# A change to a kernel

A Trainium2 kernel in raw Bass. Each change is traced through the code before it is run; then its result is given, and at the end why.

## The inputs

From the reference program:

~~~python
D_MODEL = 1024
BATCH = 1
SEQ = 256
DEPTH = 1
MEM_LEN = 256
NORM_EPS = 1e-6
SSD_HEAD_DIM = 64
SSD_HEADS = D_MODEL // SSD_HEAD_DIM
SSD_INNER = SSD_HEADS * SSD_HEAD_DIM
SSD_GROUPS = 4
SSD_HEADS_PER_GROUP = SSD_HEADS // SSD_GROUPS
SSD_STATE = 128
SSD_CONV = 4
SSD_CHUNK = 128
SSD_CONV_CH = SSD_INNER + 2 * SSD_GROUPS * SSD_STATE
FOX_HEAD_DIM = 128
FOX_HEADS = D_MODEL // FOX_HEAD_DIM
FOX_INNER = FOX_HEADS * FOX_HEAD_DIM
Q_BLOCK = 128
N_BRANCH = 2
IN_SPLITS = (SSD_INNER, SSD_CONV_CH, SSD_HEADS, FOX_INNER, FOX_INNER, FOX_INNER, FOX_HEADS, N_BRANCH * D_MODEL)
IN_COLS = sum(IN_SPLITS)
X_HEADS = 4
X_HEAD_DIM = D_MODEL // X_HEADS
N_EXPERTS = 32
TOP_K = 4
D_EXPERT = D_MODEL
SWIGLU_ALPHA = 1.702
SWIGLU_LIMIT = 7.0
EXPERT_BLOCK = 128
kernel_name = 'hybrid_ssd_fox_moe_layer'
~~~

The reference program's inputs, by name, type and shape:

~~~text
x: float32 [1, 256, 1024]
mem: float32 [1, 256, 1024]
norm_mix_g: float32 [1, 1024]
w_in: float32 [1, 1024, 8216]
conv_w: float32 [1, 4, 2048]
conv_b: float32 [1, 2048]
dt_bias: float32 [1, 16]
a_log: float32 [1, 16]
d_skip: float32 [1, 16]
ssd_norm_g: float32 [1, 1024]
w_ssd_branch: float32 [1, 1024, 1024]
b_forget: float32 [1, 8]
w_fox_branch: float32 [1, 1024, 1024]
b_gates: float32 [1, 2, 1024]
w_out: float32 [1, 1024, 1024]
norm_cross_g: float32 [1, 1024]
norm_mem_g: float32 [1, 1024]
w_cross_q: float32 [1, 1024, 1024]
w_cross_kv: float32 [1, 1024, 2048]
w_cross_o: float32 [1, 1024, 1024]
norm_ffn_g: float32 [1, 1024]
w_router: float32 [1, 1024, 32]
b_router: float32 [1, 32]
w_expert_in: float32 [1, 32, 1024, 2048]
b_expert_in: float32 [1, 32, 2048]
w_expert_out: float32 [1, 32, 1024, 1024]
b_expert_out: float32 [1, 32, 1024]
norm_final_g: float32 [1024]
~~~

## The kernel

This version passes the check below. Parts that the changes do not touch are left out, as marked.

~~~python
from contextlib import ExitStack
import numpy as np
import concourse.bass as bass
from concourse import mybir
D = 1024
S = 256
P = 128
KT = D // P
TB = S // P
SSD_H, SSD_P = 16, 64
SSD_G = 4
FOX_H = 8
X_H, X_D = 4, 256
NE, TOPK = 32, 4
DE = 1024
SLOTS = 64
MAX_EXTRA = S // SLOTS - 1
MAX_ITEMS = NE + TOPK * S // SLOTS
NI = 64
CHUNKS = 6
SLOTS_W = 10
ROUND = 5
EPS = 1e-6
LIMIT, ALPHA = 7.0, 1.702
NO_SLOT = 4096.0
MASKED = -1e30
FOX_SCALE = 128 ** -0.5
X_SCALE = X_D ** -0.5
C_Z, C_XBC, C_DT, C_Q, C_K, C_V, C_F, C_G = 0, 1024, 3072, 3088, 4112, 5136, 6160, 6168
def layer_program(nc, x, mem, norm_mix_g, w_in, conv_w, conv_b, dt_bias, a_log, d_skip, ssd_norm_g,
                  w_ssd, b_forget, w_fox, b_gates, w_out, norm_cross_g, norm_mem_g, w_cq, w_ckv, w_co,
                  norm_ffn_g, w_router, b_router, w_ein, b_ein, w_eout, b_eout, norm_final_g, out):
    f32, f32r, i32, u32 = mybir.dt.float32, mybir.dt.float32r, mybir.dt.int32, mybir.dt.uint32
    ALU = mybir.AluOpType
    ACT = mybir.ActivationFunctionType
    AX = mybir.AxisListType
    units = []
    def add(name, w, col0, *numbers):
        for n in numbers:
            units.append((name, n, w[:, col0 + 256 * n:col0 + 256 * (n + 1)]))
    win = w_in[0]
    add("xbc", win, C_XBC, *range(8))
    add("z", win, C_Z, *range(4))
    add("q", win, C_Q, *range(4))
    add("k", win, C_K, *range(4))
    add("v", win, C_V, *range(4))
    add("gate", win, C_G, *range(8))
    add("ssd", w_ssd[0], 0, *range(4))
    add("fox", w_fox[0], 0, *range(4))
    add("ck", w_ckv[0], 0, 0)
    add("out", w_out[0], 0, *range(4))
    add("ck", w_ckv[0], 0, 1, 2, 3)
# ... lines 53 to 55 left out
    NU = len(units)
    ON_ACT = {"xbc", "z", "q", "gate", "cq"}
    BY_TOKEN = {"v", "cv"}
    def unit(name, n):
        return next(u for u, (a, b, _) in enumerate(units) if (a, b) == (name, n))
    def drained(u):
        act = units[u][0] in ON_ACT
        return act, sum((units[v][0] in ON_ACT) == act for v in range(u + 1))
    SPLIT = {"u": 0, "yssd": 4, "mu": 8, "merged": 12, "u2": 16}
    SSD_FILL = {}
    for h_, n_ in zip((0, 1, 3, 4, 5, 7, 8, 9, 11, 12, 13, 15), range(12)):
        SSD_FILL[h_] = (("q", "k", "v")[n_ // 4], n_ % 4)
    FOX_FILL = {h_: ("gate", h_ + 1) for h_ in range(1, 7)} | {7: ("ssd", 0), 8: ("ssd", 1)}
    PJ = 3
    with ExitStack() as ctx:
        def sb(name, shape, dt=f32):
            return ctx.enter_context(nc.sbuf_tensor(name, shape, dt))
        def sem(name):
            return ctx.enter_context(nc.semaphore(name))
        PAGE = 2048
        arena = sb("arena", [P, 25 * PAGE])
        arena_at = nc.sbuf_base - 4 * 25 * PAGE
        def page(n, count=PAGE, at=0):
            return arena[:, n * PAGE + at:n * PAGE + at + count]
        def tiles(ap, n):
            return ap.rearrange("p (c t) -> p c t", c=n)
        def rounded(name, first, shape):
            return nc.alloc_sbuf_tensor_at(name, shape, f32r, offset=arena_at + 4 * PAGE * first)
        xin = tiles(page(0), TB)
        memin = tiles(page(1), TB)
        xb = tiles(page(2, 16 * 260), 16)
        cbm = tiles(page(4, 1536, 64), SSD_G)
        PT = page(4, 384, 64)
        xc = tiles(page(5, 2 * PAGE), 16)
        zs = tiles(page(8), KT)
        xdt = tiles(page(9), TB)
        qT, kT, V = tiles(page(0), KT), tiles(page(1), KT), tiles(page(7), TB)
        dm = [page(2, 384, 384 * j) for j in range(4)]
        ytmp = [page(3, 256, 256 * j) for j in range(2)]
        gate = tiles(page(2, 2 * PAGE), 16)
        merged = tiles(page(5), KT)
        mtmp = tiles(page(0), KT)
        ft = [page(4, 384, 448 + 384 * j) for j in range(2)]
        negc = page(4, 384, 1216)
        kxT, Vx, qx = tiles(page(6), KT), tiles(page(7), TB), tiles(page(20), KT)
        xp = [page(21, 512, 512 * j) for j in range(2)]
        xPT = page(21, 512, 1024)
        w_raw = nc.alloc_sbuf_tensor_at("w_raw", [P, 2, KT, 256], f32, offset=arena_at + 4 * PAGE * 14)
        raw_w = [w_raw[:, j, :, :] for j in range(2)]
        w_hi = rounded("w_hi", 12, [P, 4, KT, P])
        w_lo = rounded("w_lo", 10, [P, 4, KT, P])
        splits = {}
        for name, first in (("A", 16), ("B", 18), ("C", 8)):
            splits[name] = [rounded(f"{name}_{part}", first + j, [P, KT, S]) for j, part in enumerate(("hi", "lo"))]
        A_, B_, C_ = splits["A"], splits["B"], splits["C"]
        muT = tiles(page(20), KT)
        sq = tiles(page(21), KT)
        xtok = tiles(page(21), TB)
        hT = tiles(page(22), KT)
        uT = tiles(page(23), KT)
        def w_at(at, n):
            return page(12, n, at)
        xgs, xgT, glu, sig, lin, actT, ys = (w_at(512 * j, 512) for j in range(7))
        sgT, sg = w_at(3584, 256), w_at(3840, 256)
        outsb = tiles(page(1), TB)
        late = page(24)
        fmask = late[:, 0:384]
        c_g = late[:, 384:512]
        late_at = arena_at + 4 * 24 * PAGE
        acT = [nc.alloc_sbuf_tensor_at(f"acT_{part}", [24, S], f32r, offset=late_at + 4 * at)
               for part, at in (("hi", 512), ("lo", 1792))]
        dfT = late[0:24, 1536:1792]
        wdf = late[:, 768:960].rearrange("p (k n) -> p k n", k=KT)
        prow = late[:, 1024:1152]
        prow2 = late[0:16, 1152:1280]
        raw, sp, af = (tiles(late[:, at:at + 48], TB) for at in (1280, 1328, 1376))
        dt = tiles(late[:, 1424:1456], TB)
        alog, dall = late[:, 1456:1472], late[:, 1472:1488]
        dsk, bdf = late[:, 1488:1496], late[:, 1496:1520]
        W_AT = (0, 2, 4, 6, 8, 10, 23, 18, 14, 16)
        prow3 = late[0:4, 1536:1792]
        b1raw = sb("b1raw", [P, 2, 512])
        b1p = sb("b1p", [P, 2, 512], f32r)
        gfin = b1raw[:, :, :].rearrange("p a b -> p (a b)")
        halves = sb("halves", [P, P])
        selb = sb("selb", [P, P], f32r)
        pe1x = sb("pe1x", [P, NI])
        ident = sb("ident", [P, P])
        ident_r = sb("ident_r", [24, 24], f32r)
        tri = sb("tri", [P, 384])
        c_d = sb("c_d", [P, P])
        c_s = sb("c_s", [P, P])
        eps = sb("eps", [P, 1])
        prm = sb("prm", [P, 144])
        brt = sb("brt", [P, NE])
        wrt = sb("wrt", [P, KT, NE])
        actok = sb("actok", [P, TB, 24])
        st = sb("st", [P, TB])
        gst = sb("gst", [P, TB, SSD_G])
        mx = sb("mx", [P, 2, 2])
        warm = st[:, 0:1]
        rsum = sb("rsum", [P, 2, 2])
        rinv = sb("rinv", [P, 2, 2])
        iota = sb("iota", [P, 2, NI])
        iotai = sb("iotai", [P, 2, NI], i32)
        islot = sb("islot", [P, 2, NI])
        ifurther = sb("ifurther", [NE, 2, NI])
        fulls = sb("fulls", [NE, MAX_EXTRA])
        rowi = sb("rowi", [P, 1], i32)
        rowf = sb("rowf", [P, 1])
        table_at = iter(range(0, PAGE, 64))
        def table(n, rows=P):
            at = [next(table_at) for _ in range(n)][0]
            return page(20, 64 * n, at)[0:rows, :]
        def by_block(ap):
            return ap.rearrange("p (b n) -> p b n", b=TB)
        lg, em, msk, gt, posm = (by_block(table(1)) for _ in range(5))
        chosen_at = table(4)
        chosen = chosen_at.rearrange("p (b k e) -> p b k e", b=TB, k=TOPK)
        posT, lgT = chosen_at[0:NE, :], table(4, NE)
        pe2, pb2 = table(1, NE), table(1, NE)
        table(1)
        b2 = page(20, 16 * 64)
        gtT, pe1 = table(4, NE), table(1, NE)
        ipos = by_block(table(2))
        igate = by_block(table(2))
        sel = table(2)
        v8 = sb("v8", [P, TB, 8])
        i8 = sb("i8", [P, TB, 8], u32)
        i8f = sb("i8f", [P, TB, 8])
        smal = sb("smal", [P, TB, 4])
        ec = sb("ec", [NE, 8])
        meta = sb("meta", [1, NI + 1], i32)
        ps = ctx.enter_context(nc.psum_tensor("ps", [P, 8, 512], f32))
        CW, CB, G_MIX, G_CROSS, G_MEM, G_FFN, G_SSD, B_GATE = 0, 64, 80, 88, 96, 104, 112, 120
        ld_xs = [sem("ld_x0"), sem("ld_x1")]
        ld_mem, ld_prm, ld_small = sem("ld_mem"), sem("ld_prm"), sem("ld_small")
        w_loaded = [sem("w_loaded0"), sem("w_loaded1")]
        w_hi_ready, w_lo_ready = sem("w_hi_ready"), sem("w_lo_ready")
        w_done = sem("w_done")
        a_hi_ready, a_lo_ready = sem("a_hi_ready"), sem("a_lo_ready")
        act_drained, dve_drained = sem("act_drained"), sem("dve_drained")
        consts, ld_skip, dsk_ready = sem("consts"), sem("ld_skip"), sem("dsk_ready")
        pool_chain, dve_chain, act_chain = sem("pool_chain"), sem("dve_chain"), sem("act_chain")
        prm_psum, prm_ready = sem("prm_psum"), sem("prm_ready")
        tr_psum, tr_copied, tr_squared = sem("tr_psum"), sem("tr_copied"), sem("tr_squared")
        squared = sem("squared")
        sq_summed = sem("sq_summed")
        ms_psum, ms_root, st_ready, ms_rows, normed, normed_tiles = (sem("ms_psum"), sem("ms_root"), sem("st_ready"),
                                                       sem("ms_rows"), sem("normed"), sem("normed_tiles"))
        df_psum, df_raw, df_soft, df_ready = sem("df_psum"), sem("df_raw"), sem("df_soft"), sem("df_ready")
        cum_psum, cum_ready = sem("cum_psum"), sem("cum_ready")
        conv_begun, conved, xc_ready = sem("conv_begun"), sem("conved"), sem("xc_ready")
        dft_psum, dft_ready = sem("dft_psum"), sem("dft_ready")
        xdt_psum, xdt_ready = sem("xdt_psum"), sem("xdt_ready")
        cb_psum, cb_ready = sem("cb_psum"), sem("cb_ready")
        sb_psum, s_diff, s_exp, s_mt, sy_psum = (sem("sb_psum"), sem("s_diff"), sem("s_exp"),
                                                 sem("s_mt"), sem("sy_psum"))
        y_read, gated, gsq = sem("y_read"), sem("gated"), sem("gsq")
        gms_psum, g_root, gst_ready, g_rows, y_normed = (sem("gms_psum"), sem("g_root"), sem("gst_ready"),
# ... lines 216 to 236 left out
        ld_g = sem("ld_g")
        e_loaded = [sem(f"e_loaded{s}") for s in range(SLOTS_W)]
        e_used = sem("e_used")
        sel_ready, sg_ready, selb_ready = sem("sel_ready"), sem("sg_ready"), sem("selb_ready")
        h_psum, glu_ready, sig_ready, act_ready = (sem("h_psum"), sem("glu_ready"),
# ... lines 242 to 248 left out
        acc_done, f_sq, f_root, out_ready, stored = (sem("acc_done"), sem("f_sq"), sem("f_root"),
                                                     sem("out_ready"), sem("stored"))
        def e_chunk(expert, s):
            if s < 4:
                return w_ein[0, expert, 256 * s:256 * (s + 1), :].rearrange("(p c) n -> p (c n)", c=2)
            return w_eout[0, expert, 512 * (s - 4):512 * (s - 3), :].rearrange("(p c) n -> p (c n)", c=4)
        def e_slot(b):
            return page(W_AT[b], 2 * PAGE)
        block = ctx.enter_context(nc.Block())
        @block.sync
        def _(sp_):
# ... lines 260 to 262 left out
            def load(u):
                if u >= 2:
                    sp_.wait_ge(w_lo_ready, 2 * (u - 1))
                sp_.dma_start(raw_w[u % 2], units[u][2].rearrange("(k p) n -> p k n", p=P)).then_inc(w_loaded[u % 2], 16)
            def piece(n, h):
                cols = slice(PAGE * h, PAGE * (h + 1))
                sp_.dma_start(e_slot(n)[:, cols], e_chunk(n // CHUNKS, n % CHUNKS)[:, cols]).then_inc(e_loaded[n], 16)
            load(0)
            load(1)
# ... lines 272 to 278 left out
            sp_.dma_start(dall[:, :], d_skip[0].partition_broadcast(P)).then_inc(ld_skip, 16)
            sp_.dma_start(wrt[:, :, :], w_router[0].rearrange("(k p) n -> p k n", p=P)).then_inc(ld_small, 16)
            for u in range(2, unit("out", 3)):
                load(u)
                if u < 6:
                    rows = slice(32 * (u - 2), 32 * (u - 1))
                    sp_.dma_start(b1raw[rows, :, :], b_ein[0].rearrange("e (b h j) -> e b h j", b=2, h=2)[:, :, (u - 2) // 2, :]).then_inc(ld_b1, 16)
            sp_.wait_ge(a_lo_ready, SPLIT["merged"] + 4)
            ahead = [(0, 0), (0, 1), (1, 0), (1, 1), (2, 0), (2, 1), (6, 0), (6, 1)]
            for u in range(unit("out", 3), unit("cv", 1)):
                load(u)
                if ahead:
                    if ahead[0] == (6, 0):
                        sp_.wait_ge(a_lo_ready, SPLIT["u2"] + 4)
                    piece(*ahead.pop(0))
            load(unit("cv", 1))
            sp_.wait_ge(w_done, 2 * unit("cq", 3) + 2)
            piece(4, 0)
            load(unit("cv", 2))
            piece(4, 1)
            for u in range(unit("cv", 3), unit("co", 2)):
                load(u)
            sp_.wait_ge(xo_psum, X_H)
            load(unit("co", 2))
            piece(3, 0)
            load(unit("co", 3))
            piece(3, 1)
            for h in range(2):
                piece(7, h)
            sp_.wait_ge(w_lo_ready, 2 * NU)
            for h in range(2):
                piece(8, h)
            sp_.wait_ge(w_done, 2 * NU)
            for n in (5, 9):
                for h in range(2):
                    piece(n, h)
            sp_.wait_ge(item_psum, 2)
            sp_.dma_start(b2[0:NE, :], b_eout[0]).then_inc(ld_b2, 16)
            def refill(n, r):
                at = r + SLOTS_W
                sp_.wait_ge(e_used, n + 2)
                sp_.dma_start(e_slot(r % SLOTS_W), e_chunk(n_expert(n, r) + at // CHUNKS, at % CHUNKS)).then_inc(e_loaded[r % SLOTS_W], 16)
            def n_expert(n, r):
                return (n - r) // CHUNKS if isinstance(n, int) else ROUND * turn_
            sp_.wait_ge(b1_ready, 2)
            sp_.dma_start(gfin, norm_final_g.partition_broadcast(P)).then_inc(ld_g, 16)
            PER = CHUNKS * ROUND
            TURNS = (CHUNKS * NE - SLOTS_W) // PER
            with sp_.Fori(0, TURNS) as turn_:
                for r in range(PER):
                    refill(PER * turn_ + r, r)
            for r in range(CHUNKS * NE - SLOTS_W - PER * TURNS):
                refill(PER * TURNS + r, r)
            sp_.wait_ge(meta_ready, 1)
            n_items = sp_.value_load(meta[0:1, NI:NI + 1], min_val=NE, max_val=MAX_ITEMS)
            with sp_.If(n_items > NE):
                with sp_.Fori(NE, n_items) as i:
                    e = sp_.value_load(meta[0:1, bass.ds(i, 1)], min_val=0, max_val=NE - 1)
                    for s in range(CHUNKS):
                        sp_.wait_ge(e_used, CHUNKS * i + (s - 4))
                        sp_.dma_start(e_slot(s + 2), e_chunk(e, s)).then_inc(e_loaded[s + 2], 16)
            for tb in range(TB):
                for half in range(2):
                    cols = slice(512 * half, 512 * (half + 1))
                    sp_.wait_ge(out_ready, 2 * tb + half + 1)
                    sp_.dma_start(out[0, tb * P:(tb + 1) * P, cols], outsb[:, tb, cols]).then_inc(stored, 16)
            sp_.wait_ge(stored, 16 * 2 * TB)
        @block.gpsimd
        def _(pool):
            done = [0]
            def link(ins):
                done[0] += 1
                ins.then_inc(pool_chain, 1)
                pool.wait_ge(pool_chain, done[0])
            nc.gpsimd.memset(ident[:, :], 0.0).then_inc(pool_chain, 1)
            nc.gpsimd.memset(tri[:, :], 1.0).then_inc(pool_chain, 1)
            nc.gpsimd.memset(fmask[:, :], 0.0).then_inc(pool_chain, 1)
            done[0] = 3
            pool.wait_ge(pool_chain, 3)
            nc.gpsimd.affine_select(out=ident[:, :], in_=ident[:, :], compare_op=ALU.not_equal, fill=1.0,
                                    base=0, pattern=[[-1, P]], channel_multiplier=1).then_inc(consts, 1)
            nc.gpsimd.memset(c_d[:, :], 1.0 / D).then_inc(consts, 1)
            nc.gpsimd.memset(eps[:, :], EPS).then_inc(consts, 1)
            for at in (0, 256):
                nc.gpsimd.affine_select(out=tri[:, at:at + P], in_=tri[:, at:at + P], compare_op=ALU.is_ge,
                                        fill=0.0, base=0, pattern=[[1, P]], channel_multiplier=-1).then_inc(consts, 1)
                nc.gpsimd.affine_select(out=fmask[:, at:at + P], in_=fmask[:, at:at + P], compare_op=ALU.is_ge,
                                        fill=MASKED, base=0, pattern=[[-1, P]], channel_multiplier=1).then_inc(consts, 1)
            nc.gpsimd.memset(c_g[:, :], 1.0 / 256).then_inc(consts, 1)
            nc.gpsimd.memset(c_s[:, :], -float(SLOTS)).then_inc(consts, 1)
            link(nc.gpsimd.iota(iotai[:, :, :], pattern=[[0, 2], [1, NI]], base=0, channel_multiplier=0))
# ... lines 370 to 375 left out
            for h in range(2):
                rows = slice(64 * h, 64 * (h + 1))
                link(nc.gpsimd.memset(halves[rows, rows], 1.0))
            nc.gpsimd.tensor_scalar(islot[:, :, :], iota[:, :, :], -NO_SLOT, None, ALU.add).then_inc(pool_chain, 1)
            for b in range(2):
# ... lines 381 to 386 left out
            for j in range(2):
                rows = slice(64 * j, 64 * (j + 1))
                nc.gpsimd.tensor_copy(dsk[rows, :], dall[rows, j:SSD_H:2]).then_inc(dsk_ready, 1)
                pool.wait_ge(dsk_ready, j + 1)
            pool.wait_ge(ld_small, 16 * 7)
            pool.wait_ge(prm_ready, 1)
            nc.gpsimd.tensor_tensor(wrt[:, :, :], wrt[:, :, :],
                                    prm[:, G_FFN:G_FFN + KT].unsqueeze(2).to_broadcast([P, KT, NE]),
                                    ALU.mult).then_inc(wrt_ready, 1)
# ... lines 396 to 408 left out
        def _(pe):
            mm = nc.tensor.matmul
            idn = ident[:, :]
            def transposes(src, n):
                for j in range(4):
                    if n:
                        pe.wait_ge(tr_copied, 4 * (n - 1) + j + 1)
                    elif j % 2 == 0:
                        pe.wait_ge(ld_xs[j // 2], 16)
                    for c in (2 * j, 2 * j + 1):
                        for tb in range(TB):
                            at = (c % 2) * S + tb * P
                            last = nc.tensor.transpose(ps[:, 4 + j, at:at + P], src[:, tb, c * P:(c + 1) * P], idn)
                    last.then_inc(tr_psum, 1)
            def mean_squares(squares, count, summed=0):
                for c in range(KT):
                    if summed and 1 <= c <= 5:
                        continue
                    if summed and c == 0:
                        pe.wait_ge(sq_summed, summed)
                    elif c % 2 == 0:
                        pe.wait_ge(squares, count + c // 2 + 1)
                    for tb in range(TB):
                        last = mm(ps[:, 3, 508 + tb:509 + tb], sq[:, c, tb * P:(tb + 1) * P], c_d[:, 0:1],
                                  start=(c == 0 and tb == 0), stop=(c == KT - 1), skip_group_check=True)
                last.then_inc(ms_psum, 1)
            def inverse_rows(n):
                pe.wait_ge(st_ready, n + 1)
                for tb in range(TB):
                    last = mm(ps[:, 3, tb * P:(tb + 1) * P], st[:, tb:tb + 1].to_broadcast([P, P]), idn,
                              start=True, stop=True)
                last.then_inc(ms_rows, 1)
            def project(name, n, act, ready=None, between=None):
                u = unit(name, n)
                a_hi, a_lo = act
                if u >= PJ:
                    on_act, count = drained(u - PJ)
                    pe.wait_ge(act_drained if on_act else dve_drained, count)
                def tile_ready(k):
                    if ready and k % ready[2] == 0:
                        pe.wait_ge(ready[0], ready[1] + k // ready[2] + 1)
                for j in range(2):
                    o = ps[:, u % PJ, j * 256:(j + 1) * 256]
                    if name in BY_TOKEN:
                        pe.wait_ge(w_lo_ready, 2 * u + 2)
                        slots, rows = slice(2 * (u % 2), 2 * (u % 2) + 2), slice(j * P, (j + 1) * P)
                        for k in range(KT):
                            wh, wl = w_hi[:, slots, k, :], w_lo[:, slots, k, :]
                            mm(o, a_hi[:, k, rows], wh, start=(k == 0), stop=False)
                            mm(o, a_hi[:, k, rows], wl, start=False, stop=False)
                            last = mm(o, a_lo[:, k, rows], wh, start=False, stop=(k == KT - 1))
                    else:
                        pe.wait_ge(w_lo_ready, 2 * u + j + 1)
                        s = (2 * u + j) % 4
# ... lines 463 to 468 left out
                        if j == 0:
                            last.then_inc(w_done, 1)
                            if between:
                                between()
                last.then_inc(w_done, 2 if name in BY_TOKEN else 1)
            pe.wait_ge(consts, 2)
            transposes(xin, 0)
# ... lines 476 to 529 left out
            def running_sum(bank, r):
                row = ident_r[0:24, r:r + 1].to_broadcast([24, P])
                mm(ps[:, bank, 0:S], row, acT[0][:, :], start=True, stop=False)
                return mm(ps[:, bank, 0:S], row, acT[1][:, :], start=False, stop=True)
            for h in range(SSD_H + 2):
                if h < SSD_H:
                    if h < 2:
                        pe.wait_ge(cb_ready, h + 1)
                    else:
                        pe.wait_ge(s_diff, 2 * (h - 1))
                    running_sum(4 + h % 2, h).then_inc(sb_psum, 1)
                if h in SSD_FILL:
                    project(*SSD_FILL[h], A_)
                if h >= 3 and h % 2 == 1:
                    c = (h - 3) // 2
                    if c < 2:
                        pe.wait_ge(cb_ready, SSD_G)
                    else:
                        pe.wait_ge(y_read, c - 1)
                    for keys in range(TB):
                        for y in (2 * c, 2 * c + 1):
# ... lines 551 to 554 left out
                            if keys == 0:
                                mm(o[:, 0:S], x_y, dm[y % 4][:, 0:S], start=True, stop=False)
                            else:
                                mm(o[:, P:S], x_y, dm[y % 4][:, S:384], start=False, stop=True).then_inc(sy_psum, 1)
            def scores(h):
                if h >= 1:
                    pe.wait_ge(f_score, 4 * h)
                running_sum(4, SSD_H + h)
                mm(ps[:, 6 + h % 2, 0:P], qT[:, h, 0:P], kT[:, h, 0:P], start=True, stop=True)
                mm(ps[:, 6 + h % 2, P:384], qT[:, h, P:S], kT[:, h, :], start=True, stop=True).then_inc(f_psum, 1)
            pe.wait_ge(s_diff, 2 * SSD_H)
            pe.wait_ge(y_read, 7)
            on_act, count = drained(unit("k", 3))
            pe.wait_ge(dve_drained, count)
            pe.wait_ge(act_drained, drained(unit("q", 3))[1])
            scores(0)
# ... lines 571 to 588 left out
            for h in range(1, FOX_H + 1):
                if FOX_FILL[h][0] == "gate":
                    project(*FOX_FILL[h], A_)
                else:
                    project(*FOX_FILL[h], B_, (a_lo_ready, SPLIT["yssd"], 2))
                if h == 1:
# ... lines 595 to 658 left out
            def logits(n):
                for c in (2 * n, 2 * n + 1):
                    last = mm(ps[0:NE, 0, 0:S], wrt[:, c, :], hT[:, c, :], start=(c == 0), stop=(c == KT - 1))
                return last
            def by_token(c):
                for tb in range(TB):
                    last = mm(ps[:, 4 + 2 * tb + c // 4, (c % 4) * P:(c % 4 + 1) * P],
                              hT[:, c, tb * P:(tb + 1) * P], idn, start=(c % 4 == 0), stop=False,
                              skip_group_check=True)
                    if c % 4 == 3:
                        last.then_inc(tok_psum, 1)
            def pair(n):
                pe.wait_ge(dve_drained, drained(unit("co", n))[1])
                if n == 1:
                    pe.wait_ge(wrt_ready, 1)
                    logits(0)
                if n >= 1:
                    logits(n)
                by_token(2 * n)
                by_token(2 * n + 1)
# ... lines 679 to 694 left out
            def keep_clock(bank, n):
                for _ in range(n):
                    mm(ps[:, bank, 0:S], idn, tri[:, 0:S], start=True, stop=True)
# ... lines 698 to 729 left out
            def gather(i1):
                pe.wait_ge(sel_ready, 2 * i1)
                for tb in range(TB):
                    for half in range(2):
                        last = mm(ps[64 * half:64 * (half + 1), 2, :], sel[:, 64 * tb:64 * (tb + 1)],
                                  xtok[:, tb, 512 * half:512 * (half + 1)], start=(tb == 0), stop=(tb == TB - 1))
                last.then_inc(xg_psum, 1)
            def gathered_transposes(i1):
                pe.wait_ge(xg_copied, i1)
                for m in range(4):
                    at = 256 * (m // 2)
                    last = nc.tensor.transpose(ps[:, 2, m * P:(m + 1) * P], xgs[:, at + m % 2:at + 256:2], idn)
                last.then_inc(xgt_psum, 1)
            def scatter(each=None):
                for tb in range(TB):
                    for half in range(2):
                        rows = slice(64 * half, 64 * (half + 1))
                        last = mm(ps[:, 4 + 2 * tb + half, :], sgT[rows, tb * P:(tb + 1) * P], ys[rows, :],
                                  start=False, stop=bool(each), skip_group_check=True)
                    if each:
                        last.then_inc(each, 1)
                return last
            def bias(b):
                mm(ps[:, b, :], selb[:, :], b1p[:, b, :], start=True, stop=False, skip_group_check=True)
# ... lines 754 to 763 left out
            n_items = pe.value_load(meta[0:1, NI:NI + 1], min_val=NE, max_val=MAX_ITEMS)
            def item(i, slots, loads):
                pe.wait_ge(xgt_ready, i + 1)
                for s in range(4):
                    pe.wait_ge(e_loaded[slots[s]], loads[s])
                    w = e_slot(slots[s])
                    for c in range(2):
                        for b in range(2):
                            for half in range(2):
                                at = 2048 * c + b * DE + 512 * half
                                last = mm(ps[64 * half:64 * (half + 1), b, :], xg_cols[:, 2 * (s % 2) + c, s // 2, :],
                                          w[:, at:at + 512], start=False, stop=(s == 3 and c == 1), skip_group_check=True)
                    last.then_inc(h_psum if s == 3 else e_used, 2 if s == 0 else 1)
                pe.wait_ge(y_ready, i + 1)
                pe.wait_ge(sgt_ready, i + 1)
                scatter().then_inc(e_used, 1)
                gather(i + 2)
                pe.wait_ge(sg_ready, 2 * i + 2)
                for tb in range(TB):
                    last = nc.tensor.transpose(ps[:, 3, tb * P:(tb + 1) * P], sg[:, tb * P:(tb + 1) * P], idn)
                last.then_inc(sgt_psum, 1)
                pe.wait_ge(act_ready, i + 1)
                for m in range(4):
                    last = nc.tensor.transpose(ps[:, 0, m * P:(m + 1) * P], lin[:, m:512:4], idn)
                last.then_inc(at_psum, 1)
                gathered_transposes(i + 2)
                pe.wait_ge(selb_ready, i + 2)
                bias(1)
                pe.wait_ge(at_ready, i + 1)
                bias(0)
                pe.wait_ge(sgt_ready, i + 2)
                for s in range(4, 6):
                    pe.wait_ge(e_loaded[slots[s]], loads[s])
                    w = e_slot(slots[s])
                    for c in range(4):
                        for half in range(2):
                            at = D * c + 512 * half
                            last = mm(ps[64 * half:64 * (half + 1), 3, :], at_cols[:, c, s - 4, :], w[:, at:at + 512],
                                      start=(s == 4 and c == 0), stop=(s == 5 and c == 3))
                    last.then_inc(e_used if s < 5 else y_psum, 1)
            def turn(n, count):
                for j in range(count):
                    at = [CHUNKS * j + s for s in range(CHUNKS)]
                    item(ROUND * n + j, [a % SLOTS_W for a in at], [16 * (3 * n + (a // SLOTS_W + 2)) for a in at])
            FULL = NE // ROUND
            EARLY = FULL // 2
            with pe.Fori(0, EARLY) as n:
                turn(n, ROUND)
            pe.wait_ge(ld_b2, 16)
            for j in range(4):
                mm(ps[:, 4 + j, :], gtT[:, (j // 2) * P:(j // 2 + 1) * P], b2[0:NE, (j % 2) * 512:(j % 2 + 1) * 512],
                   start=False, stop=False, skip_group_check=True)
            with pe.Fori(EARLY, FULL) as n:
                turn(n, ROUND)
            turn(FULL, NE - ROUND * FULL)
            with pe.If(n_items > NE):
                with pe.Fori(NE, n_items) as i:
                    item(i, range(2, 2 + CHUNKS), [16 * i - 16 * (NE - 21)] * CHUNKS)
            pe.wait_ge(y_ready, n_items + 1)
            scatter(acc_done)
        @block.scalar
        def _(act):
            A = nc.scalar.activation
            done = [0]
            def link(ins):
                done[0] += 1
                ins.then_inc(act_chain, 1)
                act.wait_ge(act_chain, done[0])
            def squares(n, src):
                for tb in range(TB):
                    A(page(21, D, D * tb), src[:, tb, :], ACT.Square, accum_out=smal[:, tb, 2:3]).then_inc(tr_squared, 1)
            def root(n):
                act.wait_ge(*((tr_squared, 2 * n + 2) if n < 2 else (ms_psum, n - 1)))
                if n:
                    act.wait_ge(st_ready, n)
                    act.wait_ge(ms_rows, n)
                if n < 2:
                    A(st[:, :], smal[:, :, 2], ACT.Sqrt, scale=1.0 / D, bias=eps[:, :]).then_inc(ms_root, 1)
                else:
                    A(st[:, :], ps[:, 3, 508:508 + TB], ACT.Sqrt, bias=eps[:, :]).then_inc(ms_root, 1)
            def split_weights(u):
                if u == NU:
                    return
                act.wait_ge(w_loaded[u % 2], 16 * (u // 2 + 1))
                for j in range(2):
                    p = 2 * u + j
                    if p >= 4:
                        act.wait_ge(w_done, p - 3)
                    A(w_hi[:, p % 4, :, :], raw_w[u % 2][:, :, j * P:(j + 1) * P], ACT.Copy).then_inc(w_hi_ready, 1)
            def split_act(name, src, dst, ready, count, step):
                for j in range(4):
                    act.wait_ge(ready, count + step * (j + 1))
                    A(dst[0][:, 2 * j:2 * j + 2, :], src[:, 2 * j:2 * j + 2, :], ACT.Copy).then_inc(a_hi_ready, 1)
            def silu(n):
                for c in (2 * n, 2 * n + 1):
                    act.wait_ge(conved, c + 1)
                    A(xc[:, c, :], xc[:, c, :], ACT.Silu, bias=prm[:, CB + c:CB + c + 1]).then_inc(xc_ready, 1)
            def step(name, n):
                split_weights(unit(name, n) + 1)
                drain(name, n)
            def drain(name, n):
                u = unit(name, n)
                if name not in ON_ACT:
                    return
                act.wait_ge(w_done, 2 * u + 2)
                bank = ps[:, u % PJ, :]
# ... lines 870 to 876 left out
                elif name == "cq":
                    ins = A(qx[:, 2 * n:2 * n + 2, :], two, ACT.Copy, scale=X_SCALE)
                else:
                    for j in range(2):
                        c = 2 * n + j
# ... lines 882 to 939 left out
            def exps(h):
                act.wait_ge(f_score, 4 * h + 4)
                t = ft[h % 2]
                A(t[:, 0:P], t[:, 0:P], ACT.Exp, bias=mx[:, h % 2, 0:1], accum_out=rsum[:, h % 2, 0:1]).then_inc(f_exp, 1)
                A(t[:, P:384], t[:, P:384], ACT.Exp, bias=mx[:, h % 2, 1:2], accum_out=rsum[:, h % 2, 1:2]).then_inc(f_exp, 1)
# ... lines 945 to 950 left out
            def gate_sigmoid(branch):
                tiles_ = slice(8 * branch, 8 * branch + 8)
                A(gate[:, tiles_, :], gate[:, tiles_, :], ACT.Sigmoid).then_inc(gate_sig, 1)
# ... lines 954 to 985 left out
            def pair_square(name, n):
                act.wait_ge(dve_drained, drained(unit(name, n))[1])
                A(sq[:, 2 * n:2 * n + 2, :], hT[:, 2 * n:2 * n + 2, :], ACT.Square).then_inc(squared, 1)
# ... lines 989 to 1025 left out
            def tokens(tb):
                for half in range(2):
                    act.wait_ge(tok_psum, 2 * half + 2)
                    A(xtok[:, tb, 512 * half:512 * (half + 1)], ps[:, 4 + 2 * tb + half, :], ACT.Copy,
                      scale=st[:, tb:tb + 1]).then_inc(tok_ready, 1)
            act.wait_ge(st_ready, 4)
# ... lines 1032 to 1040 left out
            def gathered_copy(i1):
                act.wait_ge(xg_psum, i1)
                A(xgs, ps[:, 2, :], ACT.Copy).then_inc(xg_copied, 1)
            gathered_copy(1)
            act.wait_ge(meta_ready, 1)
            n_items = act.value_load(meta[0:1, NI:NI + 1], min_val=NE, max_val=MAX_ITEMS)
            with act.Fori(0, n_items) as i:
                act.wait_ge(glu_ready, i + 1)
                A(sig, glu, ACT.Sigmoid, scale=ALPHA).then_inc(sig_ready, 1)
# ... lines 1050 to 1064 left out
        def _(dve):
            V_ = nc.vector
            done = [0]
            def link(ins):
                done[0] += 1
                ins.then_inc(dve_chain, 1)
                dve.wait_ge(dve_chain, done[0])
            def inverse(n):
                dve.wait_ge(ms_root, n + 1)
                V_.reciprocal(st[:, :], st[:, :]).then_inc(st_ready, 1)
            def split_act(name, src, dst, j):
                dve.wait_ge(a_hi_ready, SPLIT[name] + j + 1)
                pair = slice(2 * j, 2 * j + 2)
                V_.tensor_tensor(dst[1][:, pair, :], src[:, pair, :], dst[0][:, pair, :].bitcast(f32),
                                 ALU.subtract).then_inc(a_lo_ready, 1)
# ... lines 1080 to 1095 left out
            def copies(n, dst):
                for j in range(4):
                    dve.wait_ge(tr_psum, 4 * n + j + 1)
                    V_.tensor_copy(dst[:, 2 * j:2 * j + 2, :].rearrange("p a b -> p (a b)"), ps[:, 4 + j, :]).then_inc(tr_copied, 1)
            def split_weights(u):
                if u == NU:
                    return
                for j in range(2):
                    p = 2 * u + j
                    dve.wait_ge(w_hi_ready, p + 1)
                    V_.tensor_tensor(w_lo[:, p % 4, :, :], raw_w[u % 2][:, :, j * P:(j + 1) * P],
                                     w_hi[:, p % 4, :, :].bitcast(f32), ALU.subtract).then_inc(w_lo_ready, 1)
            def step(name, n):
                split_weights(unit(name, n) + 1)
                drain(name, n)
            def drain(name, n):
                u = unit(name, n)
                if name in ON_ACT:
                    return
                dve.wait_ge(w_done, 2 * u + 2)
                bank = ps[:, u % PJ, :]
# ... lines 1117 to 1128 left out
                elif name == "fox":
                    link(V_.tensor_tensor(mtmp[:, pair, :], two, gate[:, 8 + 2 * n:10 + 2 * n, :], ALU.mult))
                    ins = V_.tensor_tensor(merged[:, pair, :], merged[:, pair, :], mtmp[:, pair, :], ALU.add)
                else:
                    ins = V_.tensor_tensor(hT[:, pair, :], hT[:, pair, :], two, ALU.add)
                ins.then_inc(dve_drained, 1)
# ... lines 1135 to 1147 left out
            def conv(n):
                pair = (2 * n, 2 * n + 1)
                for tap in range(1, 4):
                    for c in pair:
                        if tap == 1:
                            dve.wait_ge(conv_begun, c + 1)
                        else:
                            dve.wait_ge(dve_chain, done[0] - 1 if tap == 2 or c == pair[0] else done[0])
                        ins = V_.scalar_tensor_tensor(out=xc[:, c, :], in0=xb[:, c, 1 + tap:1 + tap + S],
                                                      scalar=prm[:, CW + 16 * tap + c:CW + 16 * tap + c + 1],
                                                      in1=xc[:, c, :], op0=ALU.mult, op1=ALU.add)
                        if tap < 3:
                            ins.then_inc(dve_chain, 1)
                            done[0] += 1
                        else:
                            ins.then_inc(conved, 1)
            for n in range(8):
# ... lines 1165 to 1167 left out
                if n == 0:
                    copies(1, muT)
                else:
                    conv(n - 1)
            step("z", 0)
# ... lines 1173 to 1244 left out
            def probabilities(h):
                t = ft[h % 2]
                dve.wait_ge(f_exp, 2 * h + 2)
                link(V_.reciprocal(rinv[:, h % 2, :], rsum[:, h % 2, :]))
                V_.tensor_scalar(t[:, 0:P], t[:, 0:P], rinv[:, h % 2, 0:1], None, ALU.mult).then_inc(f_norm, 1)
                V_.tensor_scalar(t[:, P:384], t[:, P:384], rinv[:, h % 2, 1:2], None, ALU.mult).then_inc(f_norm, 1)
# ... lines 1251 to 1294 left out
            for at in (32, 96):
                rows = slice(at, at + 32)
                V_.tensor_tensor(b1p[rows, :, :], b1raw[rows, :, :], b1p[rows, :, :].bitcast(f32), ALU.subtract).then_inc(b1_ready, 1)
            for n in range(4):
                step("out", n)
# ... lines 1300 to 1303 left out
            def norm_pair(j):
                for c in (2 * j, 2 * j + 1):
                    ins = V_.scalar_tensor_tensor(out=uT[:, c, :], in0=hT[:, c, :], scalar=prm[:, G_CROSS + c:G_CROSS + c + 1],
                                                  in1=ps[:, 3, 0:S], op0=ALU.mult, op1=ALU.mult)
                ins.then_inc(normed_tiles, 1)
# ... lines 1309 to 1350 left out
            for tb in range(TB):
                last = V_.max(v8[:, tb, :], lg[:, tb, :])
            link(last)
            V_.tensor_scalar(smal[:, :, 0], v8[:, :, 0], -1.0, None, ALU.mult).then_inc(top_ready, 1)
            for tb in range(TB):
                last = V_.max_index(i8[:, tb, :], v8[:, tb, :], lg[:, tb, :])
            link(last)
            link(V_.tensor_copy(i8f[:, :, :], i8[:, :, :]))
            for tb in range(TB):
                last = V_.tensor_tensor(chosen[:, tb, :, :], iota[:, 0, 0:NE].unsqueeze(1).to_broadcast([P, TOPK, NE]),
                                        i8f[:, tb, 0:TOPK].unsqueeze(2).to_broadcast([P, TOPK, NE]), ALU.is_equal)
            link(last)
            for tb in range(TB):
# ... lines 1364 to 1394 left out
            dve.wait_ge(item_psum, 1)
            V_.tensor_copy(ipos[:, :, :], ps[:, 0, 128:256].rearrange("p (a b) -> p a b", a=2)).then_inc(item_ready, 1)
            dve.wait_ge(item_ready, 1)
            dve.wait_ge(table_ready, 1)
            def selection(i, i1):
                for tb in range(TB):
                    V_.tensor_scalar(sel[:, 64 * tb:64 * (tb + 1)], islot[:, 0, :], ipos[:, tb, bass.ds(i, 1)], None,
                                     ALU.is_equal).then_inc(sel_ready, 1)
            def bias_row(i):
                V_.tensor_scalar(selb[:, :], halves[:, :], pe1x[:, bass.ds(i, 1)], None, ALU.mult).then_inc(selb_ready, 1)
            def gathered_columns(i1):
                dve.wait_ge(xgt_psum, i1)
                V_.tensor_tensor(xgT.rearrange("p (m a j) -> p m a j", m=4, a=2),
                                 ps[:, 2, :].rearrange("p (m a j) -> p m a j", m=4, a=2),
                                 prm[:, 136:144].rearrange("p (m a) -> p m a", m=4).unsqueeze(3).to_broadcast([P, 4, 2, SLOTS]),
                                 ALU.mult).then_inc(xgt_ready, 1)
# ... lines 1411 to 1415 left out
            dve.wait_ge(item_psum, 2)
            V_.tensor_copy(igate[:, :, :], ps[:, 1, 256:384].rearrange("p (a b) -> p a b", a=2)).then_inc(item_ready, 1)
            V_.tensor_copy(meta[0:1, 0:NI], ps[0:1, 1, 384:384 + NI]).then_inc(meta_ready, 1)
            dve.wait_ge(meta_ready, 1)
            gathered_columns(1)
            n_items = dve.value_load(meta[0:1, NI:NI + 1], min_val=NE, max_val=MAX_ITEMS)
            with dve.Fori(0, n_items) as i:
                dve.wait_ge(xg_psum, i + 1)
                selection(i + 1, i + 2)
                for tb in range(TB):
                    V_.tensor_scalar(sg[:, P * tb:P * (tb + 1)], islot[:, :, :].rearrange("p a b -> p (a b)"),
                                     ipos[:, tb, bass.ds(i, 1)], igate[:, tb, bass.ds(i, 1)],
                                     ALU.is_equal, ALU.mult).then_inc(sg_ready, 1)
                dve.wait_ge(h_psum, i + 1)
# ... lines 1430 to 1447 left out
INPUTS = ["x", "mem", "norm_mix_g", "w_in", "conv_w", "conv_b", "dt_bias", "a_log", "d_skip", "ssd_norm_g",
# ... lines 1449 to 1451 left out
def kernel(**inputs):
    import concourse.bacc as bacc
    from concourse.bass_utils import run_bass_kernel_spmd
    nc = bacc.Bacc("TRN2", target_bir_lowering=False, num_devices=1, dynamic_dma_scratch_size=1024)
    arrays, args = {}, []
    for name in INPUTS:
        a = np.ascontiguousarray(inputs[name])
        arrays[f"in_{name}"] = a
        args.append(nc.dram_tensor(f"in_{name}", a.shape, mybir.dt.from_np(a.dtype), kind="ExternalInput").ap())
    args.append(nc.dram_tensor("out_h", (1, S, D), mybir.dt.float32, kind="ExternalOutput").ap())
# ... lines 1462 to 1465 left out
~~~

## The check

Each version is built for the chip and then run in the instruction-level simulator with its race detector on. The run must end, and the outputs must be finite and agree with the reference within bounds. A version can fail by a data race, a semaphore race, a deadlock, NaN or inf, wrong values, a read of memory that it has not written, or a refusal by the build. The simulator fills memory that was never written with NaN and refuses most reads of bytes that still belong to an earlier tile.

## Change 1, to the kernel above

~~~diff
--- before.py
+++ after.py
@@ -18,8 +18,7 @@
 MAX_ITEMS = NE + TOPK * S // SLOTS
 NI = 64
 CHUNKS = 6
-SLOTS_W = 10
-ROUND = 5
+SLOTS_W = 11
 EPS = 1e-6
 LIMIT, ALPHA = 7.0, 1.702
 NO_SLOT = 4096.0
@@ -110,8 +109,8 @@
         A_, B_, C_ = splits["A"], splits["B"], splits["C"]
         muT = tiles(page(20), KT)
         sq = tiles(page(21), KT)
-        xtok = tiles(page(21), TB)
         hT = tiles(page(22), KT)
+        xtok = tiles(page(22), TB)
         uT = tiles(page(23), KT)
         def w_at(at, n):
             return page(12, n, at)
@@ -132,7 +131,7 @@
         dt = tiles(late[:, 1424:1456], TB)
         alog, dall = late[:, 1456:1472], late[:, 1472:1488]
         dsk, bdf = late[:, 1488:1496], late[:, 1496:1520]
-        W_AT = (0, 2, 4, 6, 8, 10, 23, 18, 14, 16)
+        W_AT = (0, 2, 4, 6, 8, 10, 23, 18, 14, 16, 20)
         prow3 = late[0:4, 1536:1792]
         b1raw = sb("b1raw", [P, 2, 512])
         b1p = sb("b1p", [P, 2, 512], f32r)
@@ -163,10 +162,11 @@
         fulls = sb("fulls", [NE, MAX_EXTRA])
         rowi = sb("rowi", [P, 1], i32)
         rowf = sb("rowf", [P, 1])
-        table_at = iter(range(0, PAGE, 64))
+        tab = sb("tab", [P, 21 * 64])
+        table_at = iter(range(0, 21 * 64, 64))
         def table(n, rows=P):
             at = [next(table_at) for _ in range(n)][0]
-            return page(20, 64 * n, at)[0:rows, :]
+            return tab[0:rows, at:at + 64 * n]
         def by_block(ap):
             return ap.rearrange("p (b n) -> p b n", b=TB)
         lg, em, msk, gt, posm = (by_block(table(1)) for _ in range(5))
@@ -175,11 +175,10 @@
         posT, lgT = chosen_at[0:NE, :], table(4, NE)
         pe2, pb2 = table(1, NE), table(1, NE)
         table(1)
-        b2 = page(20, 16 * 64)
+        b2 = tab[:, 0:16 * 64]
         gtT, pe1 = table(4, NE), table(1, NE)
-        ipos = by_block(table(2))
-        igate = by_block(table(2))
-        sel = table(2)
+        ipos, igate = (by_block(late[:, at:at + 128]) for at in (0, 128))
+        sel = late[:, 256:384]
         v8 = sb("v8", [P, TB, 8])
         i8 = sb("i8", [P, TB, 8], u32)
         i8f = sb("i8f", [P, TB, 8])
@@ -312,23 +311,17 @@
             for n in (5, 9):
                 for h in range(2):
                     piece(n, h)
+            sp_.wait_ge(ms_psum, 2)
+            for h in range(2):
+                piece(10, h)
             sp_.wait_ge(item_psum, 2)
             sp_.dma_start(b2[0:NE, :], b_eout[0]).then_inc(ld_b2, 16)
-            def refill(n, r):
-                at = r + SLOTS_W
-                sp_.wait_ge(e_used, n + 2)
-                sp_.dma_start(e_slot(r % SLOTS_W), e_chunk(n_expert(n, r) + at // CHUNKS, at % CHUNKS)).then_inc(e_loaded[r % SLOTS_W], 16)
-            def n_expert(n, r):
-                return (n - r) // CHUNKS if isinstance(n, int) else ROUND * turn_
             sp_.wait_ge(b1_ready, 2)
             sp_.dma_start(gfin, norm_final_g.partition_broadcast(P)).then_inc(ld_g, 16)
-            PER = CHUNKS * ROUND
-            TURNS = (CHUNKS * NE - SLOTS_W) // PER
-            with sp_.Fori(0, TURNS) as turn_:
-                for r in range(PER):
-                    refill(PER * turn_ + r, r)
-            for r in range(CHUNKS * NE - SLOTS_W - PER * TURNS):
-                refill(PER * TURNS + r, r)
+            for n in range(CHUNKS * NE - SLOTS_W):
+                at = n + SLOTS_W
+                sp_.wait_ge(e_used, n + 2)
+                sp_.dma_start(e_slot(at % SLOTS_W), e_chunk(at // CHUNKS, at % CHUNKS)).then_inc(e_loaded[at % SLOTS_W], 16)
             sp_.wait_ge(meta_ready, 1)
             n_items = sp_.value_load(meta[0:1, NI:NI + 1], min_val=NE, max_val=MAX_ITEMS)
             with sp_.If(n_items > NE):
@@ -336,7 +329,7 @@
                     e = sp_.value_load(meta[0:1, bass.ds(i, 1)], min_val=0, max_val=NE - 1)
                     for s in range(CHUNKS):
                         sp_.wait_ge(e_used, CHUNKS * i + (s - 4))
-                        sp_.dma_start(e_slot(s + 2), e_chunk(e, s)).then_inc(e_loaded[s + 2], 16)
+                        sp_.dma_start(e_slot(s + 5), e_chunk(e, s)).then_inc(e_loaded[s + 5], 16)
             for tb in range(TB):
                 for half in range(2):
                     cols = slice(512 * half, 512 * (half + 1))
@@ -801,24 +794,20 @@
                             last = mm(ps[64 * half:64 * (half + 1), 3, :], at_cols[:, c, s - 4, :], w[:, at:at + 512],
                                       start=(s == 4 and c == 0), stop=(s == 5 and c == 3))
                     last.then_inc(e_used if s < 5 else y_psum, 1)
-            def turn(n, count):
-                for j in range(count):
-                    at = [CHUNKS * j + s for s in range(CHUNKS)]
-                    item(ROUND * n + j, [a % SLOTS_W for a in at], [16 * (3 * n + (a // SLOTS_W + 2)) for a in at])
-            FULL = NE // ROUND
-            EARLY = FULL // 2
-            with pe.Fori(0, EARLY) as n:
-                turn(n, ROUND)
+            def expert(i):
+                at = [CHUNKS * i + s for s in range(CHUNKS)]
+                item(i, [a % SLOTS_W for a in at], [16 * (a // SLOTS_W + 2) for a in at])
+            for i in range(NE // 2):
+                expert(i)
             pe.wait_ge(ld_b2, 16)
             for j in range(4):
                 mm(ps[:, 4 + j, :], gtT[:, (j // 2) * P:(j // 2 + 1) * P], b2[0:NE, (j % 2) * 512:(j % 2 + 1) * 512],
                    start=False, stop=False, skip_group_check=True)
-            with pe.Fori(EARLY, FULL) as n:
-                turn(n, ROUND)
-            turn(FULL, NE - ROUND * FULL)
+            for i in range(NE // 2, NE):
+                expert(i)
             with pe.If(n_items > NE):
                 with pe.Fori(NE, n_items) as i:
-                    item(i, range(2, 2 + CHUNKS), [16 * i - 16 * (NE - 21)] * CHUNKS)
+                    item(i, range(5, 5 + CHUNKS), [16 * i - 16 * (NE - 19)] * CHUNKS)
             pe.wait_ge(y_ready, n_items + 1)
             scatter(acc_done)
         @block.scalar
~~~

### Trace

1. The diff, in order.
 - `SLOTS_W` goes from 10 to 11 and `ROUND` is dropped. This touches the `e_loaded` list and every slot modulus.
 - `xtok` moves from page 21 to page 22, over `hT`.
 - `W_AT` gains an eleventh entry, 20 (pages 20 and 21).
 - `tab` is a new buffer, [128, 1344] f32. The router tables and `b2` move into it from page 20.
 - `ipos`, `igate` and `sel` move to `late[:, 0:128]`, `late[:, 128:256]` and `late[:, 256:384]`.
 - Sync adds `sp_.wait_ge(ms_psum, 2)` and `piece(10, h)`.
 - The refill loop is unrolled with modulus 11. The extra-item loads use slots 5..10.
 - PE drops `turn` for `expert(i)`, and its extra items wait for `16 * i - 16 * (NE - 19)`.

2. Space, in bytes per partition.
 - The arena is 25 * 8192 = 204800.
 - `b1raw` and `b1p` are 8192 together. `tri` is 1536, `wrt` is 1024 and `prm` is 576.
 - The five [128,128] tensors `halves`, `selb`, `ident`, `c_d` and `c_s` are 2560.
 - `iota`, `iotai`, `islot` and `ifurther` are 2048.
 - `pe1x` is 256, `meta` 260, `actok` 192, `brt` 128 and `ident_r` 96. The remaining small tensors are 368.
 - These non-arena tensors come to 17236, so the old total is 222036. With `tab` (5376) it is 227412.
 - Active SBUF is 229376 bytes by the Trainium skill's SBUF page, and the constructor sets `dynamic_dma_scratch_size=1024`. If that scratch is counted per partition, 940 bytes remain. Rounding the few 4-to-16-byte tensors and `meta` up to 32 costs about 200. The sum fits, with little room.

3. Table indices. The `table` calls take 5 + 4 + 4 + 2 + 1 + 4 + 1 = 21 units, exactly 1344 columns. The last, `pe1`, sits at unit 20. `b2` is units 0..15 and `gtT` begins at unit 16 (column 1024), so the `b2` DMA does not touch `gtT`. The `b2` load still follows `item_psum` 2. Closed for `gtT`; some other table readers are among the omitted lines.

4. Does `xtok` overwrite live `hT`?
 - `tokens(tb)` writes 512 columns, and one `hT` tile is 256 columns.
 - tb 0, half 0 covers `hT` tiles 0 and 1, behind `tok_psum` 2. `by_token` reaches that count after c = 3, when `by_token` has read tiles 0 and 1.
 - tb 0, half 1 covers tiles 2 and 3, behind `tok_psum` 4. Both halves of tb 1 follow that same wait and cover tiles 4..7, which `by_token` has read by then.
 - `logits(n)` precedes `by_token(2 * n)` in `pair` for n >= 1, and `logits(0)` runs at n = 1. PE matmuls complete in order.
 - The squares are read before `st_ready` 4. No printed line contradicts this move.

5. Is slot 10 loaded while pages 20 and 21 are live? The load waits for `w_done` 2 * NU and then `ms_psum` 2. `root(3)` waits for `ms_psum` 2, so that count marks the later column-sum pass over `sq`, and its increment is on the last matmul. `qx` and `xp` belong to cross attention, earlier than the final projection. The tables and `xtok` have left these pages. Closed on the printed lines.

6. Slot counts.
 - Each slot first receives two pieces, 32 in total. PE expects `16 * (a // 11 + 2)`: chunk 0 gives 32, chunk 11 gives 48, and chunk 95 (slot 7, 95 // 11 = 8) gives 160.
 - The last static chunk in slot 5 is 181 and in slot 10 is 186. Both need 16 * 18 = 288.
 - Extra item 32 waits for 512 - 208 = 304 = 288 + 16, which is correct.

7. Can sync and PE block each other?
 - One item adds 2, 1 and 1 to `e_used` for s = 0, 1, 2, then 1 for the scatter and 1 for s = 4. That is 6 in all.
 - The refill for n = 0 needs 2, which s = 0 of item 0 gives. n = 6 needs 8, which s = 0 of item 1 gives. The last, n = 180, needs 182, which s = 0 of item 30 gives.
 - For extra item 32 the loads wait for 188 up to 193. The s = 5 load (193) needs s = 0 of item 32, whose load was issued earlier. For item 33, s = 0 needs 194, met as slot 5 is consumed. No cycle appears.

8. Which bytes do `ipos`, `igate` and `sel` occupy? `late = page(24)`, so they are arena columns 49152..49535. `e_slot(b)` returns `page(W_AT[b], 2 * PAGE)`. For b = 6, `W_AT[6]` is 23, giving columns 47104..51199, which are pages 23 and 24. Does a chunk fill both pages? For s < 4 it is 2 * 2048 = 4096 columns, and for s >= 4 it is 4 * 1024 = 4096. So `piece(6, 1)`, with `cols` 2048:4096, writes all of page 24, including the three tables.

9. Is that DMA ordered with the DVE writes?
 - `ahead` ends with (6, 0) and (6, 1), issued behind `a_lo_ready, SPLIT["u2"] + 4`, and the second signals `e_loaded[6]`.
 - DVE writes `ipos` after `item_psum` 1 and `item_ready`-related waits. No printed DVE wait names `e_loaded[6]`.
 - The first printed wait on it is PE's in `item`, for chunk 6, s = 0 of item 1. That is after `meta_ready` and the first gather, so after the `ipos` and `igate` writes.
 - The Trainium skill's DMA page says two DMAs on one queue are not ordered in completion; only the full semaphore count shows that data landed.
 - So the DMA write of page 24 and `V_.tensor_copy(ipos[:, :, :], ...)` are writes to the same bytes with no wait on `e_loaded[6]` between them.

10. Does the overlap recur? Yes. The refill for n = 6 loads chunk 17 into slot 6 once `e_used` reaches 8, during item 1. In every trip DVE reads `ipos[:, tb, bass.ds(i, 1)]` and `igate`, and writes `sel`. No printed wait on the sync side covers those accesses. PE also reads chunk 6 from page 24 while DVE writes `sel` there through `selection`. Even with lucky timing, chunk 6 would hold table values in 384 columns, and the tables would become weights after the refill, so the values would be wrong too.

11. Finding. The counts, the unrolled loops, the `xtok` move and the space all close on the printed lines. The move of the three tables into `late` does not, because slot 6 already owns page 24. The weight refill of step 10 against the DVE table accesses of the later trips is unordered on every schedule, and the race is met before any output can be compared. The forecast is a data race, with wrong values behind it.

Verdict before the run: it fails with a data race (chance of passing: 3 in 100).

### Result

The version failed with a data race.

~~~text
RaceCondition: Single-core race (core 0)
READ(arena) without proper synchronization with prior op WRITE(arena) which is DVE instruction #495, but this READ is only synchronized with DVE instructions through #494.
Prior Instruction I-8859 : DVE TensorScalarPtr out=[dt.float32@arena_set+49408:[[51200, 128], [1, 64]]] in=[dt.float32@islot_set:[[128, 128], [1, 64]], dt.float32@arena_set:R[DVE_tmp_8864][[51200, 128], [1, 1]]] op0=AluOpType.is_equal reverse0=False op1=AluOpType.bypass reverse1=False apply_transpose=False is_tensor_scalar_addr=False is_scalar_tensor_tensor=False is_tensor_tensor_scan=False negate_second_output=False  update:S[sel_ready]++1
Current Instruction I-4500 :  PE Matmult out=[dt.float32@ps_set:[[4096, 64], [1, 512]]] in=[dt.float32@arena_set+49152:[[51200, 128], [1, 512]], dt.float32@arena_set+25216:[[51200, 128], [1, 64]]] start_tensor_calc=False stop_tensor_calc=False tile_size=(128, 64) tile_position=(0, 0) 
~~~

## Trying a fix

Steps 8 and 10 found it. `arena_set+49408` is `sel`, column 256 of page 24, written for tb 0 by `selection`; the PE read at 49152 is the c = 1 half of chunk 6 in slot 6. All three tables must leave `late`: `ipos` and `igate` into spent `wrt`, `sel` into `tab`.

~~~diff
--- before.py
+++ after.py
@@ -163,6 +163,6 @@
         rowi = sb("rowi", [P, 1], i32)
         rowf = sb("rowf", [P, 1])
-        tab = sb("tab", [P, 21 * 64])
-        table_at = iter(range(0, 21 * 64, 64))
+        tab = sb("tab", [P, 23 * 64])
+        table_at = iter(range(0, 23 * 64, 64))
         def table(n, rows=P):
             at = [next(table_at) for _ in range(n)][0]
@@ -178,6 +178,7 @@
         b2 = tab[:, 0:16 * 64]
         gtT, pe1 = table(4, NE), table(1, NE)
-        ipos, igate = (by_block(late[:, at:at + 128]) for at in (0, 128))
-        sel = late[:, 256:384]
+        spent = wrt[:, :, :].rearrange("p k n -> p (k n)")
+        ipos, igate = (by_block(spent[:, at:at + 128]) for at in (0, 128))
+        sel = table(2)
         v8 = sb("v8", [P, TB, 8])
         i8 = sb("i8", [P, TB, 8], u32)
~~~

No weight slot covers `wrt` or `tab`. The logits matmuls, the printed readers of `wrt`, likely precede `item_psum` 1 through the routing chain, so `ipos` and `igate` follow them. `sel` takes columns 1344..1471, clear of `b2`. Two units add 512 bytes: 227924, leaving 428 by the trace's sum and about 224 after rounding. The main risks are that space, a left-out reader of `wrt`, and a hidden fault around slot 10. Chance of passing: 77 in 100.

The patched version passed the check.

The run confirms that the three tables fit outside the weight slots and that the space suffices. The patch cures the fault and keeps slot 10 and every move but that of the tables into `late`; it gives up 512 bytes. It was not run on a chip, and neither hunk was tested alone. "the printed readers of `wrt`" leaves out Pool, whose `tensor_tensor` also reads it before `wrt_ready`. The routing order rested, as marked, on left-out lines.

## Why change 1 failed

The rule comes from the Trainium skill's architecture page: unsynchronised access to the same memory by two engines is a hazard. DVE's trip 1 needs only `xg_psum` 2, given by `gather(2)` in item 0, and PE's item 1 meets `sel_ready` only in `gather(3)`, after its four weight passes. A chip would give wrong values whether the load of chunk 6 or the writes of `ipos` and `igate` came first: these tables are read in every trip, and the same bytes cannot hold both them and chunk 6. Before the change the tables lay in page 20, which no entry of `W_AT` then covered.

The trace in hindsight. The forecast was right. Steps 8 and 10 decided it. Step 11 put the weight refill against the DVE table accesses first; the message names a DVE write and a PE read, so the refill pair remains unconfirmed. Step 9 is false in "after `item_psum` 1 and `item_ready`-related waits": only the `item_psum` wait is printed ahead of the `ipos` copy; that copy increments `item_ready`, and the wait on it follows. Step 4 is false in "`tokens(tb)` writes 512 columns": each half writes 512, so one call writes 1024; its later bullets go by halves and stand. The sums in steps 2, 3, 6 and 7 recount correctly. The patched version passed, which supports the conclusions of steps 2 to 7 in the simulator. Steps 3, 4, 5 and 9 leaned partly on left-out lines.

To carry over. When tables move into a scratch page, check every alias of that page, including the second page of a two-page weight slot, for as long as the tables are in use.
